# A change to a kernel

A Trainium2 kernel in raw Bass. Each change is traced through the code before it is run; then its result is given, and at the end why.

## The inputs

From the reference program:

~~~python
D_MODEL = 1024
BATCH = 1
SEQ = 256
DEPTH = 2
DEC_BATCH = 8
DEC_SEQ = 1
PAST_LEN = 1024
PAGE_SIZE = 128
N_A_LAYERS = DEPTH // 2
N_B_LAYERS = DEPTH - N_A_LAYERS
RET_HEADS = D_MODEL // 256
RET_DK = D_MODEL // RET_HEADS
RET_DV = 2 * RET_DK
RET_CHUNK = 128
ROPE_BASE = 10000.0
FOX_HEADS = D_MODEL // 64
FOX_HD = 64
Q_BLOCK = 128
N_GROUPS = 4
EXPERTS_PER_GROUP = 8
N_EXPERTS = N_GROUPS * EXPERTS_PER_GROUP
TOP_K_INNER = 2
D_EXPERT = D_MODEL // 4
EPS = 1e-6
NEG_INF = -1e30
kernel_name = 'yoco_retnet_fox_hmoe_step'
~~~

The reference program's inputs, by name, type and shape:

~~~text
x_prompt: float32 [1, 256, 1024]
x_sample: float32 [8, 1, 1024]
c_prompt: float32 [1, 1024]
c_sample: float32 [8, 1024]
state_ret: float32 [1, 8, 4, 256, 512]
cache_k: float32 [80, 128, 16, 64]
cache_v: float32 [80, 128, 16, 64]
cache_logf: float32 [80, 128, 16]
page_table: int32 [8, 8]
w_mod: float32 [2, 1024, 6144]
b_mod: float32 [2, 6144]
g_mix: float32 [2, 1024]
g_ffn: float32 [2, 1024]
w_ret_in: float32 [1, 1024, 6144]
w_ret_out: float32 [1, 2048, 1024]
g_kv: float32 [1024]
w_kvmod: float32 [1024, 2048]
b_kvmod: float32 [2048]
w_kv: float32 [1024, 2048]
w_f: float32 [1024, 16]
b_f: float32 [16]
w_fq: float32 [1, 1024, 1024]
w_fo: float32 [1, 1024, 1024]
w_rg: float32 [2, 1024, 4]
w_re: float32 [2, 1024, 32]
w_e_gate: float32 [2, 1024, 8192]
w_e_up: float32 [2, 1024, 8192]
w_e_down: float32 [2, 8192, 1024]
g_final: float32 [1024]
~~~

## The kernel

This version passes the check below. Parts that the changes do not touch are left out, as marked.

~~~python
from contextlib import ExitStack
import numpy as np
import concourse.bass as bass
from concourse import mybir
F32 = mybir.dt.float32
I32 = mybir.dt.int32
BF16 = mybir.dt.bfloat16
ALU = mybir.AluOpType
ACT = mybir.ActivationFunctionType
AX = mybir.AxisListType.X
ds = bass.ds
P = 128
D = 1024
KT = D // P
TP, NS = 256, 8
T = TP + NS
NC = 1 + NS
# ... lines 18 to 24 left out
NE = NG * EG
FF = D // 4
# ... lines 27 to 32 left out
PAIRS = NE // 2
ROWS = 64
WR = ROWS - NS
XW = 10
# ... lines 37 to 43 stand in the diff
S_KV = S_FQ + 8
S_FO = S_KV + 8
S_M1C = S_FO + 4
S_M1D = S_M1C + 8
# ... lines 48 to 59 stand in the diff
for _name in MOD_AT:
    MODS[_name] = (MOD_AT[_name], len(MOD_AT[_name]), _at)
    _at += len(MOD_AT[_name])
# ... lines 63 to 72 left out
for _name, _n in (("ident", P), ("ones", P), ("fold", P // MG), ("eps", 1),
# ... lines 74 to 83 left out
V_BMOD, V_BKV, V_GAIN, V_BF = 0, 96, 112, 160
# ... lines 85 to 88 left out
def plan_homes():
    homes, last, times, r = [], {}, [0] * RL, 0
    for lo, hi, size in SPANS:
        order = [(r + j) % R for j in range(R)] + list(range(R, size))
        for n in range(lo, hi):
            at = order[(n - lo) % size]
# ... lines 95 to 101 left out
class Turns:
    def __init__(self):
        self.count = [0] * 8
        self.at = {}
    def add(self, key, bank):
        self.at[key] = (bank, self.count[bank])
        self.count[bank] += 1
L = [0, 1, 2, 3]
X0, X1, X2, M = 4, 5, 6, 7
def plan_turns():
    t = Turns()
    def mods(g, lo=0, hi=None):
        for i in range(lo, MODS[g][1] if hi is None else hi):
            t.add(("row", g, i), (X1, X2)[(MODS[g][2] + i) % 2])
        if lo == 0:
# ... lines 117 to 126 stand in the diff
    def rows(p):
        if p % 4 == 0:
# ... lines 129 to 169 left out
    for i in range(8):
# ... lines 171 to 173 left out
        if i == 5:
            t.add("sam_norm", X2)
# ... lines 176 to 182 stand in the diff
            t.add(("rout", n, m), L[(2 * n + m) % 4])
    def moe(l):
        if l == 0:
            mods("m0d", 0, 5)
# ... lines 187 to 190 left out
        for c in range(TC):
            for i in range(2):
                t.add(("ht", l, c, i), L[2 * c + i])
        if l == 0:
            mods("m0d", 5, 9)
# ... lines 196 to 271 left out
class Steps:
    def __init__(self, eng, sem):
        self.eng, self.sem, self.n, self.offset = eng, sem, 0, None
    def step(self, ins):
        ins.then_inc(self.sem, 1)
        self.n += 1
    def wait(self):
        self.eng.wait_ge(self.sem, self.n if self.offset is None else self.offset + self.n)
    def enter(self, it, per):
        self.offset, self.per, self.start = it * per, per, self.n
# ... lines 282 to 285 left out
def build(nc, consts, x_in, c_in, vecs, wsmall, wstream, kcache, vcache, lfcache, ptable, state,
          y_out, sp_out, ss_out, k_out, vp_out, vs_out, lf_out):
    at = plan_turns()
    ctx = ExitStack()
    with ctx:
        def sb(name, shape, dt=F32):
            return ctx.enter_context(nc.sbuf_tensor(name, shape, dt))
        def sem(name):
            return ctx.enter_context(nc.semaphore(name))
# ... lines 295 to 301 left out
        xn = sb("xn", [P, KT, T])
        h = sb("h", [P, KT, T])
        ring = sb("ring", [P, R, SW])
        mod = [sb(f"mod{l}", [P, 48, NC]) for l in range(2)]
# ... lines 306 to 316 left out
        arena = sb("arena", [P, arena_cols])
# ... lines 318 to 320 left out
            def take(self, *shape, rows=P):
                n = int(np.prod(shape))
                a = arena[0:rows, self.at:self.at + n]
                self.at += n
                assert self.at <= arena_cols, self.at
                if len(shape) == 2:
                    a = a.rearrange("p (a b) -> p a b", a=shape[0])
                if len(shape) == 3:
                    a = a.rearrange("p (a b c) -> p a b c", a=shape[0], b=shape[1])
                return a
# ... lines 331 to 362 left out
        me = Region(0)
        act_g = me.take(FF)
        aff = me.take(FF)
        aff_T = me.take(2, P)
# ... lines 367 to 382 stand in the diff
        r4 = me.take(8, 3, NG)
        r8 = me.take(8, 3, EG)
        r1 = me.take(8, 3)
        le4 = me.take(3, EG, NG)
        chosen = me.take(3, 3 * NE).rearrange("p i (c e) -> p i c e", c=3)
        rf = me.take(4 * NE)
        rank = rf[:, 0:2 * NE].rearrange("p (c e) -> p c e", c=2)
        first, number = rf[:, 2 * NE:3 * NE], rf[:, 3 * NE:4 * NE]
        pos = me.take(TC, NE)
        over = me.take(TC, NE)
        where = me.take(2, TC * NE).rearrange("p i (c e) -> p i c e", c=TC)
        place_of = me.take(2, TC)
        key_of = me.take(2, TC)
        more = me.take(NE)
        upto_more = me.take(2, 16 + NE)
# ... lines 398 to 404 stand in the diff
        far_val = me.take(3, XW, rows=1)
        fx = Region(0)
# ... lines 407 to 410 left out
        fv = fx.take(2, D)
        qz_cols = fx.take(NS * 260)
        qz_of = qz_cols[:, 0:NS * KT * MW].rearrange("p (b t n) -> p b t n", b=NS, t=KT)
        p_past = qz_cols[:, 0:D]
        pT_past = qz_cols[:, D:2 * D].rearrange("p (g n) -> p g n", g=NPG)
        qa = fx.take(KT, MW)
        v_sam = fx.take(D, rows=NS)
# ... lines 418 to 449 left out
        bank = [ctx.enter_context(nc.psum_tensor(f"bank{i}", [P, 512], F32)) for i in range(8)]
# ... lines 451 to 475 left out
        pick_ready = sem("pick_ready")
# ... lines 477 to 482 stand in the diff
        silu_ready = sem("silu_ready")
        far_in = [sem(f"far_in{l}") for l in range(2)]
        far_product = [sem(f"far_product{l}") for l in range(2)]
        far_silu = [sem(f"far_silu{l}") for l in range(2)]
        far_moved = [sem(f"far_moved{l}") for l in range(2)]
# ... lines 488 to 497 left out
        far_squared = [sem(f"far_squared{l}") for l in range(2)]
# ... lines 499 to 523 left out
        def c_(name, rows=P):
            a, n = CONST[name]
            return cst[0:rows, a:a + n]
        ident, ones = c_("ident"), c_("ones")
# ... lines 528 to 543 left out
        def free(key):
            return drained[at[key][0]]
        def moved(eng, key):
            b, n = at[key]
            eng.wait_ge(drained[b], n + 1)
# ... lines 549 to 609 left out
        def _(pool):
# ... lines 611 to 634 left out
            def load_page(cache, r, page_id):
                pool.dma_start(page[:, r, :], cache[ds(page_id, 1)].rearrange("a p n -> p (a n)")) \
# ... lines 637 to 642 stand in the diff
                            whole = wstream[ds(pair_of[e] + (base + n), 1)].rearrange("a p n -> p (a n)")
                            if n < 4:
# ... lines 645 to 647 left out
                            else:
                                of = whole.rearrange("p (e c) -> p e c", e=2)[:, ds(side_of[e], 1), :] \
                                    .rearrange("p e c -> p (e c)")
                                to = far_w[j][:, e * D:(e + 1) * D]
                            pool.dma_start(to, of).then_inc(far_in[l], 16)
                    with pool.Fori(0, FAR) as i:
                        pair_of = [pool.value_load(far_ids[0:1, ds(i * 2 + e, 1)], min_val=0, max_val=6 * (PAIRS - 1))
# ... lines 655 to 657 left out
                        for third in range(3):
                            pool.wait_ge(far_product[l], i * 5 + third)
# ... lines 660 to 689 left out
        def _(pe):
            first_of_slot = [False]
            def mm(out, w, rhs, start, stop, done=None):
                ins = nc.tensor.matmul(out, w, rhs, start=start, stop=stop, skip_group_check=True)
                if first_of_slot[0]:
                    ins.then_inc(slot_used, 1)
                    first_of_slot[0] = False
                elif done is not None:
                    ins.then_inc(done, 1)
# ... lines 699 to 702 left out
            def begin(key):
                b, n = at[key]
                if n > 0:
                    pe.wait_ge(drained[b], n)
                return bank[b], filled[b]
            def rms(r):
                ps, full = begin(("rms", r))
                pe.wait_ge(squared, r + 1)
# ... lines 711 to 723 stand in the diff
                for k in range(KT):
                    if tiles is not None:
# ... lines 726 to 729 left out
            def mod_turn(g, i):
                moved(pe, ("row", g, i))
                if i == 0:
                    mod_ps[g] = begin(("mod", g))
                ps, full = mod_ps[g]
                for m in range(2):
                    ins = nc.tensor.matmul(ps[:, (2 * i + m) * NC:(2 * i + m + 1) * NC],
                                           mrow[:, (MODS[g][2] + i) % 2, m * P:(m + 1) * P],
                                           c_("fold")[:, 0:NC], start=True, stop=True)
                if i == MODS[g][1] - 1:
                    ins.then_inc(full, 1)
            def mods(g, lo=0, hi=None):
                slots, n, _ = MODS[g]
                for i in range(lo, n if hi is None else hi):
                    take_slot(slots[i])
                    w = slot(slots[i])
                    ps, full = begin(("row", g, i))
                    for k in range(KT):
                        rows = slice(k % MG * MW, k % MG * MW + MW)
                        mm(ps[rows, 0:256], cs[:, k, :], w[:, k, :], k < MG, k >= KT - MG,
                           full if k == KT - 1 else None)
                    if i:
                        mod_turn(g, i - 1)
                    if i == n - 1:
                        mod_turn(g, i)
            pe.wait_ge(consts_in, 32)
# ... lines 756 to 762 stand in the diff
                ps, full = begin(key)
                for k in range(KT):
                    rows = slice(k % MG * MW, k % MG * MW + MW)
                    mm(ps[rows, 0:256], src[:, k, :], w[:, k, :], k < MG, k >= KT - MG, full if k == KT - 1 else None)
            def values(key, n, src, i, c):
                w = slot(n)
                ps, full = begin((key, i, c))
                for k in range(KT):
                    mm(ps[:, 0:256], src[:, k, c * P:(c + 1) * P], w[:, k, :], k == 0, k == KT - 1,
                       full if k == KT - 1 else None)
            for i in range(8):
# ... lines 774 to 779 stand in the diff
                for u in (2 * p, 2 * p + 1):
                    hd, b = u // NS, u % NS
# ... lines 782 to 784 left out
            def read_states(p):
# ... lines 786 to 791 left out
                ps, full = bank[X1], filled[X1]
# ... lines 793 to 897 left out
            for i in range(8):
                n = G_AT[i]
# ... lines 900 to 903 left out
                if i == 5:
                    samples_norm()
# ... lines 906 to 912 stand in the diff
                for half in range(2):
                    j = S_RO + 2 * n + half
                    pe.wait_ge(o_ready, 4 + 4 * half)
                    take_slot(j)
                    w = slot(j)
                    for m in range(2):
                        if half == 0:
                            outs.append(begin(("rout", n, m)))
                        ps, full = outs[m]
                        for k in range(KT):
                            mm(ps[:, 0:T], w[:, k, m * P:(m + 1) * P], oret[:, half * KT + k, :],
                               half == 0 and k == 0, half == 1 and k == KT - 1,
                               full if half == 1 and k == KT - 1 else None)
                    if half == 0 and n:
                        rms_pair(1, n - 1, xn)
            def moe(l, base):
# ... lines 929 to 984 left out
                def spread_routes():
                    pe.wait_ge(gates_ready, l + 1)
                    for i, of in enumerate((key_of, r1[:, 2:4, 0:TC])):
                        ps, full = begin(("spread", l, i))
                        for j in range(2):
                            for c in range(TC):
# ... lines 991 to 995 left out
                    for e in range(2):
                        mm(ps[:, 0:PAIRS], c_("spread", NS)[:, e * P:(e + 1) * P], by_pair[:, e, :], e == 0, e == 1,
                           full if e else None)
                def gates_by_row():
                    pe.wait_ge(gate_cols_ready, l + 1)
                    for i in range(2):
                        ps, full = begin(("row_gate", l, i))
                        for k in range(4):
                            ins = nc.tensor.transpose(ps[:, k * P:(k + 1) * P],
                                                      gate_cols[:, 4 * i + k].rearrange("p e n -> p (e n)"), ident)
# ... lines 1006 to 1017 stand in the diff
                    pe.wait_ge(xw_ready, 2 * (PAIRS * l + p) + 2)
                    for j in range(4):
                        take_slot(n + j)
                        w = slot(n + j, 4)
                        for k in range(2):
                            for e in range(2):
                                rows = slice(ROWS * e, ROWS * e + ROWS)
# ... lines 1025 to 1038 left out
                    outs = [begin(("Y", l, p, i)) for i in range(2)]
                    for q in range(2):
# ... lines 1041 to 1044 left out
                        for i in range(2):
                            ps, full = outs[i]
                            for e in range(2):
                                rows = slice(ROWS * e, ROWS * e + ROWS)
                                mm(ps[rows, :], aff_T[:, q, rows], w[:, e, i * 512:(i + 1) * 512], q == 0, q == 1,
# ... lines 1050 to 1056 stand in the diff
                    with pe.Fori(0, FAR) as i:
                        pe.wait_ge(far_moved[l], i * 5 + 1)
                        for j in range(4):
# ... lines 1060 to 1062 left out
                            for k in range(2):
                                for e in range(2):
                                    rows = slice(ROWS * e, ROWS * e + ROWS)
                                    mm(bank[0][rows, :], xw[:, 0, 2 * j + k, rows], w[:, 2 * k + e, :], j + k == 0,
                                       j * k == 3, far_product[l] if j % 2 and k * e else None)
                        pe.wait_ge(far_moved[l], i * 5 + 2)
                        for q in range(2):
                            ins = nc.tensor.transpose(bank[1][:, q * P:(q + 1) * P], aff[:, q * P:(q + 1) * P], ident)
                        ins.then_inc(far_product[l], 1)
                        pe.wait_ge(far_moved[l], i * 5 + 3)
                        pe.wait_ge(far_in[l], i * 192 + 192)
                        for q in range(2):
                            w = far_w[q].rearrange("p (e c) -> p e c", e=2)
                            for n in range(2):
                                for e in range(2):
                                    rows = slice(ROWS * e, ROWS * e + ROWS)
                                    mm(bank[2 + n][rows, :], aff_T[:, q, rows], w[:, e, n * 512:(n + 1) * 512],
# ... lines 1080 to 1093 stand in the diff
                for m in range(2):
                    columns(("fq", i, m), S_FQ + 2 * i, m, h, KT if i + m == 0 else None)
# ... lines 1096 to 1100 left out
            def strip(s):
                return slice(MW * s, MW * s + MW)
            def key_pages(n):
                group, b = n // NS, n % NS
                cols = slice(group % 2 * 256, group % 2 * 256 + 256)
# ... lines 1106 to 1111 left out
                keys = page[:, r:r + 2, :].rearrange("p e (t n) -> p t e n", t=KT)
# ... lines 1113 to 1168 left out
            def head_scores(b):
                halves = [begin(("ps", hh, b)) for hh in range(2)]
                for c in range(2):
                    cols = slice(0, P) if c == 0 else slice(P, 3 * P)
                    keys = slice(0, (c + 1) * P)
# ... lines 1174 to 1239 left out
            for n in range(4):
                take_slot(FO_AT[n])
                for m in range(2):
                    columns(("fout", n, m), FO_AT[n], m, fo)
                    if n and m == 0:
                        rms_pair(3, n - 1, xn)
# ... lines 1246 to 1252 stand in the diff
                if scale is None:
                    return nc.scalar.activation(out, in_, ACT.Copy)
                return nc.scalar.activation(out, in_, ACT.Copy, scale=scale)
# ... lines 1256 to 1258 left out
            eps = c_("eps")
            def mods(g, lo=0, hi=None):
                for i in range(lo, MODS[g][1] if hi is None else hi):
                    ps = result(act, ("row", g, i))
                    copy(mrow[:, (MODS[g][2] + i) % 2, :], ps[:, 0:256]).then_inc(free(("row", g, i)), 1)
            def square_pair(r, i, sq):
                if r % 2 == 0 and i < 3:
                    moved(act, ("sum", r // 2 - 1, PAIRS - 1, 2 * i + 1))
                else:
                    act.wait_ge(x_pair, (0, 4, 5, 9)[r - 1] + (i if r % 2 else 0) + 1)
                pair = slice(2 * i, 2 * i + 2)
                nc.scalar.activation(sq[:, pair, :], x[:, pair, :], ACT.Square).then_inc(sq_pair, 1)
# ... lines 1271 to 1281 left out
            nc.scalar.activation(xn[:], x[:], ACT.Square).then_inc(squared, 1)
# ... lines 1283 to 1285 left out
            def scale_state(u):
                act.wait_ge(state_in[u % SB], 16 * (u // SB + 1))
                copy(st(u), st(u), GAMMA[u // NS]).then_inc(state_scaled, 1)
            def sample_rows(hd):
                ps = result(act, ("os", hd))
                copy(osb, ps[:]).then_inc(free(("os", hd)), 1)
            def head_square(hd):
# ... lines 1293 to 1295 left out
                nc.scalar.activation(squares, oret[:, 4 * hd:4 * hd + 4, 0:TP], ACT.Square).then_inc(o_squared, 1)
# ... lines 1297 to 1303 left out
            for i in range(8):
                for c in range(2):
                    ps = result(act, ("v", i, c))
                    copy(vtok[:, c, i * 256:(i + 1) * 256], ps[:, 0:256]).then_inc(free(("v", i, c)), 1)
# ... lines 1308 to 1312 left out
            for hd in range(RH):
                for v in range(4):
                    ps = result(act, ("ro", hd, v))
                    copy(oret[:, 4 * hd + v, 0:TP], ps[:, 0:TP]).then_inc(free(("ro", hd, v)), 1)
# ... lines 1317 to 1319 left out
                for s in range(2):
                    ps = result(act, ("rs", hd, s))
                    copy(sp_sb[:, s, :], ps[:]).then_inc(free(("rs", hd, s)), 1)
# ... lines 1323 to 1333 left out
            for i in range(8):
# ... lines 1335 to 1342 left out
                    sample_rows(3)
                if i == 5:
# ... lines 1345 to 1351 stand in the diff
                    for i in range(3):
                        square_pair(1, i, xn)
                    mods("m0d", 0, 2)
                else:
                    square_pair(3, 0, xn)
                    mods("m1c", 2, 4)
                    square_pair(3, 1, xn)
                    square_pair(3, 2, xn)
                    mods("m1c", 4, 6)
                square_pair(1 + 2 * l, 3, xn)
                rms_root(1 + 2 * l)
                if l == 0:
                    mods("m0d", 2, 5)
                else:
                    mods("m1c", 6)
                prompt_tiles(1 + 2 * l, coef, mod[l][:, 8 * SH2:8 * SH2 + 8, :])
                ps = result(act, ("logits", l))
                copy(lgT, ps[0:36, 0:T]).then_inc(free(("logits", l)), 1)
                for c in range(TC):
                    for i in range(2):
                        ps = result(act, ("ht", l, c, i))
                        copy(h_tok[:, c, i * 512:(i + 1) * 512], ps[:]).then_inc(free(("ht", l, c, i)), 1)
# ... lines 1374 to 1378 left out
                copy(count_T, ps[0:NE, 0:P]).then_inc(free(("count", l)), 1)
# ... lines 1380 to 1386 left out
                for k in range(KT):
                    ps = result(act, ("sorted", l, k))
                    copy(x_sorted[:, k, 0:PICKS], ps[:]).then_inc(free(("sorted", l, k)), 1)
                for p in range(PAIRS):
                    ps = result(act, ("GU", l, p))
                    nc.scalar.activation(act_g, ps[:, 0:FF], ACT.Silu).then_inc(silu_ready, 1)
                    if p == 0:
                        ps = result(act, ("spread", l, 1))
                        copy(gates, ps[:]).then_inc(free(("spread", l, 1)), 1)
                        for i in range(2):
                            ps = result(act, ("row_gate", l, i))
# ... lines 1398 to 1413 stand in the diff
            prompt_tiles(2, coef2, mod[1][:, 8 * SH1:8 * SH1 + 8, :])
            mods("kvm", 5)
            for i in range(4):
                for m in range(2):
                    ps = result(act, ("fq", i, m))
                    copy(fq[:, 2 * i + m, :], ps[:, 0:T], HD ** -0.5).then_inc(free(("fq", i, m)), 1)
# ... lines 1420 to 1424 left out
            for i in range(4):
                for m in range(2):
                    ps = result(act, ("fk", i, m))
                    copy(fk[:, 2 * i + m, :], ps[:, 0:T]).then_inc(free(("fk", i, m)), 1)
# ... lines 1429 to 1433 left out
            for i in range(4):
                for c in range(2):
                    ps = result(act, ("fv", i, c))
                    copy(fv[:, c, i * 256:(i + 1) * 256], ps[:, 0:256]).then_inc(free(("fv", i, c)), 1)
            act.wait_ge(shift_ready, 1)
            for i in range(2):
                ps = result(act, ("scores", i))
                nc.scalar.activation(p_past[:, i * 512:(i + 1) * 512], ps[:], ACT.Exp, bias=sneg,
                                     accum_out=sum3[:, i:i + 1]).then_inc(free(("scores", i)), 1)
# ... lines 1443 to 1450 left out
            def head_exp(b):
                for hh in range(2):
                    act.wait_ge(neg_max, 2 * b + hh + 1)
                    nc.scalar.activation(p_sb[:, hh, 0:P], s_sb[:, hh, 0:P], ACT.Exp, bias=hneg[:, hh, 0:1],
                                         accum_out=hsum[:, hh, 0:1])
                    nc.scalar.activation(p_sb[:, hh, P:3 * P], s_sb[:, hh, P:3 * P], ACT.Exp,
                                         bias=hneg[:, hh, 1:2], accum_out=hsum[:, hh, 1:2]).then_inc(p_raw, 1)
            ps = result(act, ("pastT", 0))
            copy(pT_past[:, 0:4, :], ps[:].rearrange("p (g n) -> p g n", g=4)).then_inc(free(("pastT", 0)), 1)
            for b in range(NS):
                head_exp(b)
                for hh in range(2):
                    ps = result(act, ("pT", hh, b))
                    copy(pT_sb[:, hh, :], ps[:, 0:3 * P]).then_inc(free(("pT", hh, b)), 1)
                ps = result(act, ("po", b))
# ... lines 1466 to 1472 stand in the diff
                copy(h[:, k, :], xn[:, k, :], gain[G_FINAL][:, k:k + 1]).then_inc(h_tile, 1)
            act.wait_ge(stored, 16 * 2)
# ... lines 1475 to 1477 left out
        def _(dve):
            own_steps = Steps(dve, dve_steps)
            step, wait = own_steps.step, own_steps.wait
            tt, stt, tsc = nc.vector.tensor_tensor, nc.vector.scalar_tensor_tensor, nc.vector.tensor_scalar
# ... lines 1482 to 1484 left out
            def add_bias(g, parts):
                ps = result(dve, ("mod", g))
                at_col = 0
                for out, v0 in parts:
                    tiles = out.shape[1]
                    ins = tt(out, ps[:, at_col:at_col + tiles * NC].rearrange("p (t c) -> p t c", c=NC),
                             bc(vec[:, v0:v0 + tiles].unsqueeze(2), [P, tiles, NC]), ALU.add)
                    at_col += tiles * NC
                ins.then_inc(free(("mod", g)), 1)
                moved(dve, ("mod", g))
# ... lines 1495 to 1502 left out
            def normalise_tiles(r, cf, sh):
# ... lines 1504 to 1511 left out
                for k in range(KT):
                    tt(xn[:, k, 0:TP], x[:, k, 0:TP], rstd[:, 0:TP], ALU.mult).then_inc(xn_tile, 1)
            def modulate(out, cf, g, table, shift, scale):
# ... lines 1515 to 1517 left out
                step(tt(out[:, :, TP:T], xn[:, :, TP:T], cf[:, :, 1:NC], ALU.mult))
                for k in range(KT):
                    tsc(out[:, k, 0:TP], xn[:, k, 0:TP], cf[:, k, 0:1], sh[:, k, 0:1], ALU.mult, ALU.add)
# ... lines 1521 to 1523 left out
            add_bias("m0a", [(mod[0][:, 0:16, :], V_BMOD)])
# ... lines 1525 to 1531 stand in the diff
                ps0 = result(dve, ("qk", i, 0))
                ps1 = result(dve, ("qk", i, 1))
# ... lines 1534 to 1538 left out
                step(tt(rot[:, 2, :], ps0[:, 0:T], sin, ALU.mult))
                step(tt(rot[:, 3, :], ps1[:, 0:T], cos, ALU.mult))
# ... lines 1541 to 1546 stand in the diff
                wait()
                step(tt(past_pre[:, :, g, :], past_pre[:, :, g - 1, :], past_lf[:, :, g - 1, :], ALU.add))
# ... lines 1549 to 1575 left out
            def rows_out(hd):
# ... lines 1577 to 1581 left out
                tt(rest, ps[:], out, ALU.subtract).then_inc(free(("vfold", hd)), 1)
# ... lines 1583 to 1698 left out
            def moe(l):
# ... lines 1700 to 1737 left out
                tt(r1[:, 6, :], r1[:, 4, :], r1[:, 2, :], ALU.subtract).then_inc(route_x, 1)
# ... lines 1739 to 1819 left out
                step(stt(r1[:, 1, :], r1[:, 7, :], 1.0, r1[:, 0, :], ALU.add, ALU.mult))
# ... lines 1821 to 1825 left out
                step(tsc(sample_w[:, 0, :], chosen[0:NS, 0, 2, :], r1[0:NS, 2, 2:3], None, ALU.mult))
                wait()
                stt(sample_w[:, 1, :], chosen[0:NS, 1, 2, :], r1[0:NS, 3, 2:3], sample_w[:, 0, :], ALU.mult, ALU.add) \
# ... lines 1829 to 1831 left out
                def take_windows(p):
                    for e in range(2):
                        start = start_of(slice(2 * p + e, 2 * p + e + 1))
# ... lines 1835 to 1844 stand in the diff
                        moved(dve, ("sum", l, p - 1, KT - 1))
                    for k in range(KT):
# ... lines 1847 to 1852 left out
                    take_windows(p)
                for e in range(2):
# ... lines 1855 to 1860 stand in the diff
                    tt(aff, ps[:, FF:2 * FF], act_g, ALU.mult).then_inc(free(("GU", l, p)), 1)
                    if p == 0:
                        ps = result(dve, ("spread", l, 0))
                        nc.vector.tensor_copy(keys, ps[:]).then_inc(free(("spread", l, 0)), 1)
                        ps = result(dve, ("sample_gates", l))
                        nc.vector.tensor_copy(sg[:, 0:PAIRS], ps[:, 0:PAIRS]).then_inc(free(("sample_gates", l)), 1)
# ... lines 1867 to 1869 left out
                    else:
                        add_rows(p - 1)
# ... lines 1872 to 1883 stand in the diff
                        moved(dve, ("sum", l, PAIRS - 1, k))
# ... lines 1885 to 1891 stand in the diff
                        match_rows(0, c_("rowkey")[:, ds(i + PAIRS, 1)], sg[:, ds(i + PAIRS, 1)], far_own, far_moved[l])
                        dve.wait_ge(far_product[l], i * 5 + 2)
                        dve.wait_ge(far_silu[l], i + 1)
                        tt(aff, bank[0][:, FF:2 * FF], act_g, ALU.mult).then_inc(far_moved[l], 1)
                        dve.wait_ge(far_product[l], i * 5 + 3)
# ... lines 1897 to 1906 stand in the diff
                        ins.then_inc(far_moved[l], 1)
                        far_own.leave(FAR)
                    dve.wait_ge(far_moved[l], 5 * FAR)
                wait()
                tsc(ms[:, 0, 0:1], ms[:, 0, 0:1], 0.0, None, ALU.mult).then_inc(x_pair, 1)
            moe(0)
            scaling(coef2, G_MIX1, mod[1], SC1)
            normalise_tiles(2, coef2, mod[1][:, 8 * SH1:8 * SH1 + 8, :])
            step(nc.vector.memset(n2s, 0.0))
            step(nc.vector.memset(lf_rep, 0.0))
            step(nc.vector.tensor_copy(only_bf, c_("negeye")))
            add_bias("kvm", [(kvmod[:], V_BKV)])
# ... lines 1919 to 1922 left out
            half = [slice(64 * r, 64 * r + 64) for r in range(2)]
# ... lines 1924 to 1941 left out
            tsc(fz[:, 0, :], ps[0:FH, 0:T], vec[0:FH, V_BF:V_BF + 1], None, ALU.add).then_inc(free("flogit"), 1)
            moved(dve, "flogit")
            stt(fz[:, 1, :], fz[:, 0, :], -1.0, fz[:, 0, :], ALU.mult, ALU.min).then_inc(f_neg, 1)
            dve.wait_ge(f_exp, 2)
            stt(fz[:, 1, :], fz[:, 0, :], 0.0, fz[:, 3, :], ALU.min, ALU.subtract).then_inc(logf_ready, 1)
# ... lines 1947 to 1963 left out
            tt(F_rest[:, 0, :], ps[:, 0:TP], F_piece[:, 0, :], ALU.subtract).then_inc(free("F"), 1)
# ... lines 1965 to 1987 left out
            tt(own8, ps[:, 0:NS], c_("of_sample"), ALU.mult).then_inc(free("own"), 1)
# ... lines 1989 to 1998 left out
            tsc(sneg, sneg, -1.0, None, ALU.mult).then_inc(shift_ready, 1)
# ... lines 2000 to 2002 left out
            def head_max(b, hh):
                ps = result(dve, ("ps", hh, b))
                tt(s_sb[:, hh, :], ps[:, 0:3 * P], c_("causal"), ALU.add).then_inc(free(("ps", hh, b)), 1)
# ... lines 2006 to 2009 left out
                tsc(hneg[:, hh, :], hmax[:, hh, :], -1.0, None, ALU.mult).then_inc(neg_max, 1)
            def norm_p(b, hh):
# ... lines 2012 to 2015 left out
                tsc(p_sb[:, hh, P:3 * P], p_sb[:, hh, P:3 * P], hinv[:, hh, 1:2], None, ALU.mult).then_inc(p_ready, 1)
# ... lines 2017 to 2068 left out
            for k in range(KT):
                tt(xn[:, k, :], x[:, k, :], rstd[:], ALU.mult).then_inc(xn_tile, 1)
# ... lines 2071 to 2111 left out
    for half in range(2):
# ... lines 2113 to 2162 left out
    ins = {
        "consts": constants(),
        "x_in": features(np.concatenate([a["x_prompt"][0], a["x_sample"][:, 0]])),
        "c_in": features(np.concatenate([a["c_prompt"], a["c_sample"]])),
        "vecs": vectors,
        "wsmall": np.concatenate(small, 1),
# ... lines 2169 to 2199 left out
~~~

## The check

Each version is built for the chip and then run in the instruction-level simulator with its race detector on. The run must end, and the outputs must be finite and agree with the reference within bounds. A version can fail by a data race, a semaphore race, a deadlock, NaN or inf, wrong values, a read of memory that it has not written, or a refusal by the build. The simulator fills memory that was never written with NaN and refuses most reads of bytes that still belong to an earlier tile.

## Change 1, to the kernel above

~~~diff
--- before.py
+++ after.py
@@ -37,7 +37,7 @@
 FAR = XW // 2
 TC = TP // P
 TROWS = [min(P, T - c * P) for c in range(3)]
-S_M0A, S_M0B, S_RET, S_M0C, S_RO, S_M0D, S_MOE0 = 0, 8, 12, 36, 44, 52, 64
+S_M0A, S_RET, S_RO, S_M0D, S_MOE0 = 0, 8, 44, 52, 64
 S_KVM = S_MOE0 + 3 * NE
 S_FQ = S_KVM + 8
 S_M1B = S_FQ + 1
@@ -48,12 +48,12 @@
 S_MOE1 = S_M1D + 4
 S_WIDE0 = S_RO
 SLOTS = S_MOE1 + 3 * NE
-QK_AT = [S_RET + i for i in range(8)]
-V_AT = [S_RET + 8 + i for i in range(8)]
-G_AT = [S_RET + 16 + i for i in range(8)]
+QK_AT = [S_RET + i for i in (0, 2, 4, 6, 8, 9, 10, 11)]
+V_AT = [S_RET + 12 + i for i in range(8)]
+G_AT = [S_RET + 20 + i for i in (0, 1, 2, 3, 4, 7, 10, 13)]
 FO_AT = [S_FO + i for i in (0, 3, 6, 7)]
-MOD_AT = {"m0a": [S_M0A + i for i in range(8)], "m0b": [S_M0B + i for i in range(4)],
-          "m0c": [S_M0C + i for i in range(8)], "m0d": [S_M0D + i for i in range(12)],
+MOD_AT = {"m0a": [S_M0A + i for i in range(8)], "m0b": [S_RET + i for i in (1, 3, 5, 7)],
+          "m0c": [S_RET + 20 + i for i in (5, 6, 8, 9, 11, 12, 14, 15)], "m0d": [S_M0D + i for i in range(12)],
           "kvm": [S_KVM + i for i in range(8)], "m1b": [S_M1B + 2 * i for i in range(4)],
           "m1c": [S_FO + i for i in (1, 2, 4, 5, 8, 9, 10, 11)], "m1d": [S_M1D + i for i in range(4)]}
 MODS, _at = {}, 0
@@ -117,10 +117,11 @@
             t.add(("mod", g), M)
     t.add(("rms", 0), X0)
     mods("m0a")
-    mods("m0b")
     for i in range(8):
         for m in range(2):
             t.add(("qk", i, m), L[(2 * i + m) % 4])
+        if i < 4:
+            mods("m0b", i, i + 1)
     def spread(p):
         for u in (2 * p, 2 * p + 1):
             t.add(("vb", u), (X0, M)[u % 2])
@@ -176,7 +177,8 @@
         t.add(("g", i, 1), L[(2 * i + 1) % 4])
         if i in AT_G:
             rows(AT_G[i])
-    mods("m0c")
+        if i >= 4:
+            mods("m0c", 2 * i - 8, 2 * i - 6)
     t.add(("rms", 1), X0)
     for n in range(4):
         for m in range(2):
@@ -367,16 +369,18 @@
         xw = me.take(2, KT, 2 * ROWS)
         x_sorted = me.take(KT, PICKS + WR)
         y_sb = me.take(D)
-        sq_at = me.at
         h_tok = me.take(TC, D)
         gate_cols = h_tok.rearrange("p c n -> p (c n)")[:, 0:D].rearrange("p (k e n) -> p k e n", k=KT, e=2)
-        me.take(KT * T - TC * D)
+        y_piece = h_tok.rearrange("p c n -> p (c n)")[:, 0:3 * D // 2].bitcast(BF16).rearrange("p (j n) -> p j n", j=3)
         pick = me.take(TC, PICKS)
         row_gate = pick.rearrange("p c n -> p (c n)")
         keys = me.take(2 * TP)
         gates = me.take(2 * TP)
         match = me.take(2 * TP)
-        G = me.take(2, T)
+        same = me.take(TP // 2).bitcast(BF16)
+        G = me.take(T).bitcast(BF16).rearrange("p (b n) -> p b n", b=2)
+        w_sum = me.take(1)
+        w_row = me.take(1)
         sg = me.take(PAIRS + FAR)
         lg = me.take(3, 36)
         lgT = me.take(T, rows=36)
@@ -398,7 +402,6 @@
         before_more = me.take(NE)
         far_base = me.take(NE)
         count_T = me.take(P, rows=NE)
-        sq_last = arena[:, sq_at:sq_at + KT * T].rearrange("p (k n) -> p k n", k=KT)
         sample_w = me.take(2, NE, rows=NS)
         far_of = me.take(2, XW, NE, rows=1)
         far_part = me.take(3, XW * NE, rows=1).rearrange("p r (j e) -> p r j e", j=XW)
@@ -477,6 +480,12 @@
         gates_ready = sem("gates_ready")
         gate_cols_ready = sem("gate_cols_ready")
         match_ready = sem("match_ready")
+        y_ready = sem("y_ready")
+        y_top = sem("y_top")
+        y_rest = sem("y_rest")
+        y_mid = sem("y_mid")
+        y_low = sem("y_low")
+        sq_read = sem("sq_read")
         far_known = sem("far_known")
         windows_ready = sem("windows_ready")
         xw_ready = sem("xw_ready")
@@ -637,6 +646,7 @@
                     .then_inc(page_in[r], 16)
             def far_weights(l):
                 with pool.If(further(pool, l) > 0):
+                    pool.wait_ge(sq_read, l + 1)
                     base = (S_MOE0, S_MOE1)[l]
                     def load(pair_of, side_of, j, n):
                         for e in range(2):
@@ -711,13 +721,13 @@
                 for k in range(KT):
                     mm(ps[:, 0:T], ones, xn[:, k, :], k == 0, k == KT - 1, full if k == KT - 1 else None)
             rms_ps = {}
-            def rms_pair(r, i, sq):
+            def rms_pair(r, i, sq, done=None):
                 if i == 0:
                     rms_ps[r] = begin(("rms", r))
                 ps, full = rms_ps[r]
                 pe.wait_ge(sq_pair, 4 * (r - 1) + i + 1)
                 for k in (2 * i, 2 * i + 1):
-                    mm(ps[:, 0:T], ones, sq[:, k, :], k == 0, k == KT - 1, full if k == KT - 1 else None)
+                    mm(ps[:, 0:T], ones, sq[:, k, :], k == 0, k == KT - 1, full if k == KT - 1 else done if k % 2 else None)
             def columns(key, n, m, src, tiles=None):
                 w = slot(n)
                 ps, full = begin(key)
@@ -756,7 +766,6 @@
             rms(0)
             pe.wait_ge(cond_ready, 1)
             mods("m0a")
-            mods("m0b")
             pe.wait_ge(h_ready, 1)
             def samples_in(key, n, src):
                 w = slot(n)
@@ -774,6 +783,8 @@
                 take_slot(QK_AT[i])
                 for m in range(2):
                     columns(("qk", i, m), QK_AT[i], m, h)
+                if i < 4:
+                    mods("m0b", i, i + 1)
             zeros = bc(ident[0:NS, NS:NS + 1], [NS, P])
             qz_rows = qz.rearrange("p s h n -> p (s h n)")
             def spread_rows(p):
@@ -906,7 +917,8 @@
                 columns(("g", i, 1), n, 1, h)
                 if i in AT_G:
                     read_states(AT_G[i])
-            mods("m0c")
+                if i >= 4:
+                    mods("m0c", 2 * i - 8, 2 * i - 6)
             pe.wait_ge(sam_ready, 1)
             for n in range(4):
                 outs = []
@@ -1006,12 +1018,14 @@
                         ins.then_inc(full, 1)
                 def add_rows(p, ks):
                     if ks[0] == 0:
-                        moved(pe, ("Y", l, p, 0))
-                        moved(pe, ("Y", l, p, 1))
                         pe.wait_ge(match_ready, PAIRS * l + p + 1)
                     for k in ks:
+                        if k % 4 == 0:
+                            pe.wait_ge(y_low, 2 * (PAIRS * l + p) + k // 4 + 1)
                         ps, full = begin(("sum", l, p, k))
-                        mm(ps[:, 0:T], y_sb[:, k * P:(k + 1) * P], G[:, p % 2, :], True, True, full)
+                        for j in range(3):
+                            mm(ps[:, 0:T], y_piece[:, j, k * P:(k + 1) * P], G[:, p % 2, :], j == 0, j == 2,
+                               full if j == 2 else None)
                 for p in range(PAIRS):
                     n = base + 6 * p
                     ps, full = begin(("GU", l, p))
@@ -1050,7 +1064,7 @@
                                    full if q * e else None)
                 add_rows(PAIRS - 1, range(KT))
                 for i in range(3):
-                    rms_pair(2 + 2 * l, i, sq_last)
+                    rms_pair(2 + 2 * l, i, xn, sq_read if i == 2 else None)
                 with pe.If(further(pe, l) > 0):
                     for k in range(4, KT):
                         moved(pe, ("sum", l, PAIRS - 1, k))
@@ -1080,14 +1094,15 @@
                                        q == 0, q == 1, far_product[l] if q * n * e else None)
                         pe.wait_ge(far_moved[l], i * 5 + 4)
                         for k in range(KT):
-                            mm(bank[k][:, 0:T], y_sb[:, k * P:(k + 1) * P], G[:, 0, :], True, True,
-                               far_product[l] if k == KT - 1 else None)
+                            for j in range(3):
+                                mm(bank[k][:, 0:T], y_piece[:, j, k * P:(k + 1) * P], G[:, 0, :], j == 0, j == 2,
+                                   far_product[l] if k == KT - 1 and j == 2 else None)
                     pe.wait_ge(far_squared[l], 1)
                     for k in range(6):
-                        mm(rms_ps[2 + 2 * l][0][:, 0:T], ones, sq_last[:, k, :], k == 0, False)
+                        mm(rms_ps[2 + 2 * l][0][:, 0:T], ones, xn[:, k, :], k == 0, False)
             moe(0, S_MOE0)
             mods("kvm", 0, 2)
-            rms_pair(2, 3, sq_last)
+            rms_pair(2, 3, xn)
             mods("kvm", 2)
             for i in range(4):
                 take_slot(S_FQ + 2 * i)
@@ -1246,7 +1261,7 @@
                 if n < 2:
                     mods("m1c", 2 * n, 2 * n + 2)
             moe(1, S_MOE1)
-            rms_pair(4, 3, sq_last)
+            rms_pair(4, 3, xn)
         @block.scalar
         def _(act):
             def copy(out, in_, scale=None):
@@ -1345,7 +1360,8 @@
                     root_s = norm_s[:, 0, :, :]
                     moved(act, "sam_norm")
                     nc.scalar.activation(root_s, root_s, ACT.Sqrt, bias=eps, scale=1.0 / RV).then_inc(sam_rooted, 1)
-            mods("m0c")
+                if i >= 4:
+                    mods("m0c", 2 * i - 8, 2 * i - 6)
             def moe(l):
                 if l == 0:
                     act.wait_ge(state_out[SB - 1], 16 * len(range(SB - 1, NS * RH, SB)))
@@ -1398,16 +1414,20 @@
                             copy(row_gate[:, i * 512:(i + 1) * 512], ps[:]).then_inc(free(("row_gate", l, i)), 1)
                     ps = result(act, ("aT", l, p))
                     copy(aff_T, ps[:, 0:2 * P].rearrange("p (m n) -> p m n", m=2)).then_inc(free(("aT", l, p)), 1)
+                    for j, (given, taken) in enumerate(((y_ready, y_top), (y_rest, y_mid))):
+                        for i in range(2):
+                            act.wait_ge(given, 2 * (PAIRS * l + p) + i + 1)
+                            copy(y_piece[:, j, i * 512:(i + 1) * 512], y_sb[:, i * 512:(i + 1) * 512]).then_inc(taken, 1)
                 for i in range(3):
-                    square_pair(2 + 2 * l, i, sq_last)
+                    square_pair(2 + 2 * l, i, xn)
                 with act.If(further(act, l) > 0):
                     with act.Fori(0, FAR) as i:
                         act.wait_ge(far_product[l], i * 5 + 2)
                         nc.scalar.activation(act_g, bank[0][:, 0:FF], ACT.Silu).then_inc(far_silu[l], 1)
                     act.wait_ge(far_moved[l], 5 * FAR)
-                    nc.scalar.activation(sq_last[:, 0:6, :], x[:, 0:6, :], ACT.Square).then_inc(far_squared[l], 1)
+                    nc.scalar.activation(xn[:, 0:6, :], x[:, 0:6, :], ACT.Square).then_inc(far_squared[l], 1)
             moe(0)
-            square_pair(2, 3, sq_last)
+            square_pair(2, 3, xn)
             mods("kvm", 0, 2)
             rms_root(2)
             mods("kvm", 2, 5)
@@ -1466,7 +1486,7 @@
                 copy(fo[:, b, 0:TP], ps[:, 0:TP]).then_inc(free(("po", b)), 1)
             mods("m1c", 0, 2)
             moe(1)
-            square_pair(4, 3, sq_last)
+            square_pair(4, 3, xn)
             rms_root(4)
             for k in range(KT):
                 act.wait_ge(xn_tile, 3 * KT + k + 1)
@@ -1525,7 +1545,6 @@
             modulate(h, coef, G_MIX0, mod[0], SH1, SC1)
             dve.wait_ge(h_ready, 1)
             nc.vector.tensor_copy(hs[:, :, 0:NS], h[:, :, TP:T]).then_inc(hs_ready, 1)
-            add_bias("m0b", [(mod[0][:, 16:24, :], V_BMOD + 16)])
             dve.wait_ge(rest_in, 32)
             for i in range(8):
                 cos, sin = (c_("cosq"), c_("sinq")) if i < 4 else (c_("cosk"), c_("sink"))
@@ -1541,6 +1560,8 @@
                 wait()
                 tt(qk[:, 2 * i, :], rot[:, 0, :], rot[:, 1, :], ALU.subtract).then_inc(free(("qk", i, 0)), 1)
                 tt(qk[:, 2 * i + 1, :], rot[:, 2, :], rot[:, 3, :], ALU.add).then_inc(free(("qk", i, 1)), 1)
+                if i == 4:
+                    add_bias("m0b", [(mod[0][:, 16:24, :], V_BMOD + 16)])
             step(nc.vector.memset(past_pre[:, :, 0, :], 0.0))
             dve.wait_ge(lf_in, 16 * NPAGES)
             for g in range(1, NPG):
@@ -1835,10 +1856,11 @@
                         nc.vector.tensor_copy(xw[:, p % 2, :, ROWS * e:ROWS * e + WR], x_sorted[:, :, ds(start, WR)]) \
                             .then_inc(xw_ready, 1)
                 def match_rows(buf, key, sample, steps, done):
-                    steps.step(stt(match, keys, key, gates, ALU.is_equal, ALU.mult))
-                    steps.step(tsc(G[:, buf, TP:T], c_("mask"), sample, None, ALU.mult))
+                    steps.step(tsc(same, keys[:, TP:2 * TP], key, None, ALU.is_equal))
+                    steps.step(stt(match, keys, key, gates, ALU.is_equal, ALU.mult, accum_out=w_sum))
                     steps.wait()
-                    tt(G[:, buf, 0:TP], match[:, 0:TP], match[:, TP:2 * TP], ALU.add).then_inc(done, 1)
+                    steps.step(tt(w_row, w_sum, sample, ALU.add))
+                    stt(G[:, buf, 0:TP], keys[:, 0:TP], key, same, ALU.is_equal, ALU.add).then_inc(done, 1)
                 gate = mod[l][:, 8 * GT2:8 * GT2 + 8, :]
                 def add_rows(p):
                     if p:
@@ -1855,6 +1877,8 @@
                     nc.vector.tensor_copy(gate_cols[:, :, e, 0:WR], bc(gate[:, :, 0:1], [P, KT, WR]))
                     ins = nc.vector.tensor_copy(gate_cols[:, :, e, WR:ROWS], gate[:, :, 1:NC])
                 ins.then_inc(gate_cols_ready, 1)
+                for b in range(2):
+                    nc.vector.tensor_copy(G[:, b, TP:T], c_("mask"))
                 for p in range(PAIRS):
                     ps = result(dve, ("GU", l, p))
                     dve.wait_ge(silu_ready, PAIRS * l + p + 1)
@@ -1872,12 +1896,20 @@
                     if p + 2 < PAIRS:
                         take_windows(p + 2)
                     match_rows(p % 2, c_("rowkey")[:, p:p + 1], sg[:, p:p + 1], own_steps, match_ready)
-                    for i in range(2):
+                    wait()
+                    halves = [slice(i * 512, (i + 1) * 512) for i in range(2)]
+                    for i, half in enumerate(halves):
                         if p == 0:
                             moved(dve, ("row_gate", l, i))
                         ps = result(dve, ("Y", l, p, i))
-                        half = slice(i * 512, (i + 1) * 512)
-                        tt(y_sb[:, half], ps[:], row_gate[:, half], ALU.mult).then_inc(free(("Y", l, p, i)), 1)
+                        stt(y_sb[:, half], ps[:], w_row, row_gate[:, half], ALU.mult, ALU.mult).then_inc(y_ready, 1)
+                    for i, half in enumerate(halves):
+                        dve.wait_ge(y_top, 2 * (PAIRS * l + p) + i + 1)
+                        ins = tt(y_sb[:, half], y_sb[:, half], y_piece[:, 0, half], ALU.subtract)
+                        ins.then_inc(y_rest, 1)
+                    for i, half in enumerate(halves):
+                        dve.wait_ge(y_mid, 2 * (PAIRS * l + p) + i + 1)
+                        tt(y_piece[:, 2, half], y_sb[:, half], y_piece[:, 1, half], ALU.subtract).then_inc(y_low, 1)
                 add_rows(PAIRS - 1)
                 with dve.If(further(dve, l) > 0):
                     for k in range(4, KT):
@@ -1885,7 +1917,7 @@
                     dve.wait_ge(sq_pair, 4 * (1 + 2 * l) + 3)
                     far_own = Steps(dve, far_steps[l])
                     with dve.Fori(0, FAR) as i:
-                        far_own.enter(i, 2)
+                        far_own.enter(i, 8)
                         for e in range(2):
                             start = start_of(ds(i * 2 + (NE + e), 1))
                             nc.vector.tensor_copy(xw[:, 0, :, ROWS * e:ROWS * e + WR], x_sorted[:, :, ds(start, WR)])
@@ -1897,10 +1929,18 @@
                         nc.vector.tensor_copy(aff_T, bank[1][:, 0:2 * P].rearrange("p (m n) -> p m n", m=2)) \
                             .then_inc(far_moved[l], 1)
                         dve.wait_ge(far_product[l], i * 5 + 4)
+                        far_own.wait()
                         for n in range(2):
                             half = slice(n * 512, (n + 1) * 512)
-                            ins = tt(y_sb[:, half], bank[2 + n][:], row_gate[:, half], ALU.mult)
-                        ins.then_inc(far_moved[l], 1)
+                            far_own.step(stt(y_sb[:, half], bank[2 + n][:], w_row, row_gate[:, half], ALU.mult, ALU.mult))
+                        far_own.wait()
+                        far_own.step(nc.vector.tensor_copy(y_piece[:, 0], y_sb))
+                        far_own.wait()
+                        far_own.step(tt(y_sb, y_sb, y_piece[:, 0], ALU.subtract))
+                        far_own.wait()
+                        far_own.step(nc.vector.tensor_copy(y_piece[:, 1], y_sb))
+                        far_own.wait()
+                        tt(y_piece[:, 2], y_sb, y_piece[:, 1], ALU.subtract).then_inc(far_moved[l], 1)
                         dve.wait_ge(far_product[l], i * 5 + 5)
                         for k in range(KT):
                             ins = tt(x[:, k, :], x[:, k, :], bank[k][:, 0:T], ALU.add)
~~~

### Trace

1. The hunks in diff order.
 - Slot table: m0b goes into S_RET+(1,3,5,7), m0c into S_RET+20+(5,6,8,9,11,12,14,15). QK_AT, V_AT and G_AT are renumbered.
 - `plan_turns`: m0b and m0c turns are interleaved with the qk and g loops (banks X1, X2, M).
 - Arena: `sq_at` and `sq_last` go. `y_piece` (bf16, 3 x 1024) lies over `h_tok`. `same`, `w_sum` and `w_row` are new, and `G` becomes bf16.
 - Semaphores: y_ready, y_top, y_rest, y_mid, y_low, sq_read.
 - Pool: a wait on `sq_read` before the far weights.
 - PE: `rms_pair` gains `done`; the m0b and m0c calls move; `add_rows` does three bf16 matmuls per k and drops two `moved` waits; squares are read from `xn`; the far sum changes the same way.
 - ACT: m0c moves; two rounds of y_piece copies per pair; squares go into `xn`.
 - DVE: m0b bias comes after qk 4; `match_rows` is rewritten; the mask is copied into G; Y evacuation becomes a three-piece split; far steps go from 2 to 8 per trip.

2. Slot order. m0a takes 0..7. The qk loop then takes 8, 9 (m0b 0), 10, 11, 12, 13, 14, 15, then 16..19. V takes 20..27. G takes 28..32, then m0c 33, 34, G 35, m0c 36, 37, G 38, m0c 39, 40, G 41, m0c 42, 43. S_RO is 44. PE consumes them in that order with no gap. The host packing is left out.

3. Does interleaving break `mrow` or bank M? `mod_turn(g, i-1)` runs after row i, so mrow parity i is overwritten only after row i+2 is filled, and PE issues that after mod_turn(i). MATMULs complete in program order, per the Trainium skill's TensorE page. m0b ends after qk 3. DVE drains it after qk 4, which needs only L banks. For m0c, plan order and PE order agree (g, rows, mods). AT_G is left out, so that part stays unjudged.

4. Sizes and aliasing. `3 * D // 2` = 1536 fp32 columns, within h_tok's 2048. gate_cols covers the first 1024 of these. ACT writes y_piece at p = 0 only after its own row_gate copies, whose PSUM source was filled by the transposes reading gate_cols. That closes. `same` is 128 fp32 columns, 256 bf16. G is 264 fp32 columns, 2 x 264 bf16. Space: `sq_last` padding of 64 and 264 of G go, 130 arrive; the arena shrinks.

5. `xn` as the square buffer. ACT's `square_pair(2 + 2 * l, i, xn)` waits for `moved(act, ("sum", ...))`, which DVE increments long after it read xn. PE reads tiles 0..5, and `sq_read` rises once, at k = 5 (`done if k % 2` with i == 2 only). Pool waits for l + 1. The count matches.

6. `match_rows`. `same` and `match` are stepped and waited on before `w_row` and G read them. A row has at most one token, so y scaled by `w_sum + sample` with a 0/1 G should equal the former product, provided keys are unique; the key construction is left out. The mask copies carry no increment, but a later DVE instruction raises match_ready, and ScalarE/VectorE queues are strict FIFO; gate_cols already relies on the same form (first copy bare, last one incrementing). Far steps: 3 in match_rows, 2 stt, copy, subtract, copy = 8, equal to `enter(i, 8)`.

7. The handshake for pair p. DVE: y_ready twice, then y_rest twice after y_top, then y_low twice after y_mid. ACT: waits for y_ready 2q+i+1, raises y_top, waits for y_rest, raises y_mid. PE waits for y_low 2q+1 at k = 0 and 2q+2 at k = 4. With q = 0 the values are 1, 2; at q = 15 they are 31, 32. No cycle arises among these. y_piece of p-1 is read by PE before DVE drains sums p-1, which precedes y_ready of p. Ordered.

8. What of the bank turns of Y? PE still runs `outs = [begin(("Y", l, p, i)) for i in range(2)]`, and `begin` does `pe.wait_ge(drained[b], n)` when n > 0, with n the bank's turn number from `Turns.add`. The removed DVE line was
 `tt(y_sb[:, half], ps[:], row_gate[:, half], ALU.mult).then_inc(free(("Y", l, p, i)), 1)`.
 Its replacement is
 `stt(y_sb[:, half], ps[:], w_row, row_gate[:, half], ALU.mult, ALU.mult).then_inc(y_ready, 1)`.
 `free(key)` is `drained[at[key][0]]`. Is that increment placed elsewhere? The subtracts end in `ins.then_inc(y_rest, 1)` and `.then_inc(y_low, 1)`; the ACT copies end in `.then_inc(taken, 1)`, with `taken` being y_top or y_mid; match_rows raises match_ready. No added line names `free(("Y", ...))`. PE's two `moved(pe, ("Y", l, p, i))` waits are removed, but the Y turns remain: the plan of moe is altered by no hunk, and `begin` still looks up the key.

9. Follow the count. Let Y(0,0,0) be turn n on bank b. Before it, drained[b] reaches n and begin passes. DVE reads the bank and raises only y_ready, so drained[b] stays n. The next key on b has turn n+1 and its begin waits for n+1. Only a drain of that bank could raise it, and every later turn on b must first be begun by PE. PE is a single stream, so it stops there. With PAIRS = 16 there are 32 Y turns per layer and only eight banks, besides sum, GU, aT and rms turns, so a second turn on a Y bank certainly arrives, in layer 0 within the first pairs or, at the latest, by reuse for a later Y. Could another surplus increment cover it? The earlier code had one drain per turn and no hunk adds a drain.

10. After PE stops: DVE waits for a result PE never fills, ACT likewise, and the weight ring fills. Nothing else raises drained[b].

11. Weighing. The slots, aliases, split handshake and far counts hold on the printed lines; the accumulator output of the new stt and the unseen AT_G are lesser doubts. The missing release of the Y banks is met on every schedule, in the first MoE layer, before any output is compared. Because PE halts before it overwrites the unreleased bank, no race precedes it. The forecast is a hang.

Verdict before the run: it deadlocks (chance of passing: 4 in 100).

### Result

The version deadlocked.

~~~text
DeadlockException: Deadlock detected!
simulate(): machine quiescent with 23 timeline(s) still parked — deadlock:
  core 0 I-10368: parked on SemWait { wait: SyncWait { sync_type: semaphore, id: 102, ant_name: Some("filled2"), wait_mode: sem_ge_imm, wait_value: Some(22), wait_reg: None }, receive_overhead_ns: 7 }
  core 0 I-13364: parked on SemWait { wait: SyncWait { sync_type: semaphore, id: 127, ant_name: Some("slot_used"), wait_mode: sem_ge_reg, wait_value: None, wait_reg: Some("SP_tmp_185") }, receive_overhead_ns: 0 }
  core 0 I-13408: parked on SemWait { wait: SyncWait { sync_type: semaphore, id: 127, ant_name: Some("slot_used"), wait_mode: sem_ge_imm, wait_value: Some(151), wait_reg: None }, receive_overhead_ns: 8 }
  core 0 I-4127: parked on SemWait { wait: SyncWait { sync_type: semaphore, id: 110, ant_name: Some("drained2"), wait_mode: sem_ge_imm, wait_value: Some(21), wait_reg: None }, receive_overhead_ns: 12 }
  core 0 I-8739: parked on SemWait { wait: SyncWait { sync_type: semaphore, id: 172, ant_name: Some("y_ready"), wait_mode: sem_ge_imm, wait_value: Some(3), wait_reg: None }, receive_overhead_ns: 8 }
[cut]
~~~

## Trying a fix

Steps 8 and 9 found it. `I-4127` waits for `drained2` to reach 21, and `I-10368` for `filled2` to reach 22: turn 21 on bank 2 cannot begin. `y_ready` at 3 is ACT's first wait of pair 1, so pair 0's Y was read but never released.

~~~diff
--- before.py
+++ after.py
@@ -481,5 +481,4 @@
         gate_cols_ready = sem("gate_cols_ready")
         match_ready = sem("match_ready")
-        y_ready = sem("y_ready")
         y_top = sem("y_top")
         y_rest = sem("y_rest")
@@ -1415,8 +1414,10 @@
                     ps = result(act, ("aT", l, p))
                     copy(aff_T, ps[:, 0:2 * P].rearrange("p (m n) -> p m n", m=2)).then_inc(free(("aT", l, p)), 1)
-                    for j, (given, taken) in enumerate(((y_ready, y_top), (y_rest, y_mid))):
-                        for i in range(2):
-                            act.wait_ge(given, 2 * (PAIRS * l + p) + i + 1)
-                            copy(y_piece[:, j, i * 512:(i + 1) * 512], y_sb[:, i * 512:(i + 1) * 512]).then_inc(taken, 1)
+                    for i in range(2):
+                        moved(act, ("Y", l, p, i))
+                        copy(y_piece[:, 0, i * 512:(i + 1) * 512], y_sb[:, i * 512:(i + 1) * 512]).then_inc(y_top, 1)
+                    for i in range(2):
+                        act.wait_ge(y_rest, 2 * (PAIRS * l + p) + i + 1)
+                        copy(y_piece[:, 1, i * 512:(i + 1) * 512], y_sb[:, i * 512:(i + 1) * 512]).then_inc(y_mid, 1)
                 for i in range(3):
                     square_pair(2 + 2 * l, i, xn)
@@ -1903,5 +1904,6 @@
                             moved(dve, ("row_gate", l, i))
                         ps = result(dve, ("Y", l, p, i))
-                        stt(y_sb[:, half], ps[:], w_row, row_gate[:, half], ALU.mult, ALU.mult).then_inc(y_ready, 1)
+                        stt(y_sb[:, half], ps[:], w_row, row_gate[:, half], ALU.mult, ALU.mult) \
+                            .then_inc(free(("Y", l, p, i)), 1)
                     for i, half in enumerate(halves):
                         dve.wait_ge(y_top, 2 * (PAIRS * l + p) + i + 1)
~~~

Each Y turn again gets one drain, raised by its only PSUM reader, and ACT takes that same count in place of `y_ready`. A later increment of that semaphore needs PE's next `begin`, which waits for the counted one, so no semaphore race enters. No space is added. What remains is what the hang hid: the accumulator output, the uniqueness of keys, the reuse of `h_tok` and `xn`, and the far trips. The printed lines order these, so a pass is likely. Chance of passing: 80 in 100.

The patched version passed the check.

The run confirms that the drain restored on DVE's `stt`, with ACT waiting on it through `moved`, ends the hang; it was not run on a chip. The patch cures the fault and gives up only `y_ready`. The forecast's "The printed lines order these" is false for the uniqueness of keys, since the key construction is left out. Whether the far weights reuse `xn` is not shown either, since `far_w` is defined on left-out lines. No run tested the other hunks alone, nor shows whether the far branch was taken.

## Why change 1 failed

The rule comes from the code: `begin` makes PE wait `pe.wait_ge(drained[b], n)`, so each earlier turn on a bank owes one increment of that bank's drained semaphore. Before the change, the `tt` that read Y paid it itself with `.then_inc(free(("Y", l, p, i)), 1)`.

A chip would hang too (not run): the Trainium skill's hang page names an unsatisfiable set of semaphore waits as a cause of kernel hangs.

The trace in hindsight. The forecast of a hang was right; steps 8 and 9 decided it, and "within the first pairs" held, since ACT stopped at pair 1.

Step 10 is false in "ACT likewise": the ACT wait that the message prints is on `y_ready`, for an increment of DVE's, not for a result that PE fills.

Step 6 is wrong that `match` is read: `w_row` reads `w_sum`, which the same instruction writes, and G reads `same`. The waits cover both.

Step 4 is false in "the arena shrinks": no hunk changes `arena_cols`. What shrinks, by 198 columns, is what `me` takes of the arena.

Step 3 left AT_G open and step 6 assumed unique keys, both on left-out lines. The patched version keeps both as they were, and its pass settles them for this check only.

To carry over. When a change moves or replaces the increment on the last reader of a PSUM bank, check that the increment which releases the bank's turn to PE is still made once per turn, by that reader or by an instruction ordered after it.
